# A change to a kernel

A Trainium2 kernel in raw Bass. Each change is traced through the code before it is run; then its result is given, and at the end why.

## The inputs

From the reference program:

~~~python
D_MODEL = 1024
BATCH = 1
SEQ = 1024
DEPTH = 1
DEC_BATCH = 8
DEC_SEQ = 1
PAST_LEN = 2048
PAGE_SIZE = 128
HEAD_DIM = 64
RET_WIDTH = D_MODEL // 2
RET_HEADS = RET_WIDTH // HEAD_DIM
NSA_WIDTH = D_MODEL - RET_WIDTH
NSA_HEADS = NSA_WIDTH // HEAD_DIM
NSA_KV_HEADS = 2
NSA_GROUP = NSA_HEADS // NSA_KV_HEADS
KV_WIDTH = NSA_KV_HEADS * HEAD_DIM
MIX_WIDTH = RET_WIDTH + NSA_WIDTH
N_BRANCH = 3
IN_SPLITS = (RET_WIDTH, RET_WIDTH, RET_WIDTH, RET_WIDTH, NSA_WIDTH,
             KV_WIDTH, KV_WIDTH, KV_WIDTH, KV_WIDTH, KV_WIDTH, KV_WIDTH,
             NSA_HEADS * N_BRANCH)
IN_WIDTH = 4 * RET_WIDTH + NSA_WIDTH + 6 * KV_WIDTH + NSA_HEADS * N_BRANCH
D_FF = 4 * D_MODEL
CMP_BLOCK = 64
CMP_HIDDEN = HEAD_DIM
N_SELECT = 16
WINDOW = 512
Q_BLOCK = 128
RET_CHUNK = 128
ROPE_BASE = 10000.0
EPS = 1e-6
NEG = -1e30
SCALE = HEAD_DIM ** -0.5
kernel_name = 'hymba_retnet_nsa_step'
~~~

The reference program's inputs, by name, type and shape:

~~~text
x_prompt: float32 [1, 1024, 1024]
x_sample: float32 [8, 1, 1024]
state_ret: float32 [1, 8, 8, 64, 64]
cache_cmp_k: float32 [1, 160, 128, 2, 64]
cache_cmp_v: float32 [1, 160, 128, 2, 64]
cache_sel_k: float32 [1, 160, 128, 2, 64]
cache_sel_v: float32 [1, 160, 128, 2, 64]
cache_win_k: float32 [1, 8, 512, 2, 64]
cache_win_v: float32 [1, 8, 512, 2, 64]
page_table: int32 [8, 16]
ln_pre_mix: float32 [1, 1024]
w_in: float32 [1, 1024, 3352]
ret_gn_w: float32 [1, 512]
cmp_pos_k: float32 [1, 64, 64]
cmp_w1_k: float32 [1, 64, 64, 64]
cmp_w2_k: float32 [1, 64, 64]
cmp_pos_v: float32 [1, 64, 64]
cmp_w1_v: float32 [1, 64, 64, 64]
cmp_w2_v: float32 [1, 64, 64]
w_o: float32 [1, 1024, 1024]
ln_post_mix: float32 [1, 1024]
ln_pre_ffn: float32 [1, 1024]
w_up: float32 [1, 1024, 4096]
w_down: float32 [1, 4096, 1024]
ln_post_ffn: float32 [1, 1024]
~~~

## The kernel

This version passes the check below. Parts that the changes do not touch are left out, as marked.

~~~python
import math
from contextlib import ExitStack
import numpy as np
import concourse.bass as bass
from concourse import mybir
ALU = mybir.AluOpType
ACT = mybir.ActivationFunctionType
AX = mybir.AxisListType
F32 = mybir.dt.float32
F32R = mybir.dt.float32r
BF16 = mybir.dt.bfloat16
I32 = mybir.dt.int32
P = 128
D_MODEL, SEQ, DEC = 1024, 1024, 8
HD = 64
RH, NH, G, R = 8, 8, 2, 4
PAST, PAGE, WIN = 2048, 128, 512
# ... lines 18 to 23 left out
TOK = SEQ + DEC
# ... lines 25 to 32 left out
CP = 40
_COLS = [("ident", P), ("perm", P), ("center", P), ("ones", P), ("causal", P), ("winlow", P),
         ("cos", TOK), ("sin", TOK), ("inner", RH * P), ("qdec", 4 * P), ("kdec", RH), ("cdec", 4),
         ("gamma", 4), ("cmpbias", NB * CP), ("cmpvalid", NB * CP),
         ("headmean2", 2)]
_DEC_COLS = [("ownblocks", DEC * G * NBLK), ("ownrow", DEC), ("earlier", NBLK * NBLK), ("headrows", ROWS)]
def _places(columns):
    at, o = {}, 0
    for name, width in columns:
        at[name] = (o, o + width)
        o += width
    return at, o
CO, CW = _places(_COLS)
DO, DW = _places(_DEC_COLS)
def constants():
    main, decoded = np.zeros((P, CW), np.float32), np.zeros((ROWS, DW), np.float32)
    def put(name, a):
        a = np.asarray(a, np.float32)
        c, (lo, hi) = (main, CO[name]) if name in CO else (decoded, DO[name])
        c[:a.shape[0], lo:hi] = a.reshape(a.shape[0], hi - lo)
# ... lines 53 to 78 left out
    place = np.arange(CP)
# ... lines 80 to 83 left out
    row = np.arange(ROWS)
    own = row[:, None] // R == np.arange(DEC * G)[None, :]
# ... lines 86 to 88 left out
    put("earlier", np.broadcast_to(nu[None, None, :] < nu[None, :, None], (ROWS, NBLK, NBLK)))
    put("ownrow", row[:, None] // NH == np.arange(DEC)[None, :])
    put("headrows", row[:, None] // R == row[None, :] // R)
# ... lines 92 to 111 left out
class Memory:
    def __init__(self, nc):
# ... lines 114 to 121 left out
        self.ident_bf = self.place("ident_bf", [P, P], BF16, o + 1280)
        self.causal_bf = self.place("causal_bf", [P, P], BF16, o + 1536)
# ... lines 124 to 134 left out
        self.hi = self.place("act_hi", [P, KT, TOK], F32R, o)
        self.lo = self.place("act_lo", [P, KT, TOK], F32R, o + KT * T1)
        o += 70208
        self.N = o
        self.nqT = self.place("nqT", [P, 4, TOK], F32, o)
# ... lines 140 to 148 left out
        lo = (base + CO["cos"][0] * 4 + 31) // 32 * 32
        self.kcsT = self.place("cmp_kT_decoded", [HD, 4 * P], F32, lo)
        self.kcpT = self.place("cmp_kT_prompt", [P, G, CP], F32, lo + 2048)
        self.vcs = self.place("cmp_v_decoded", [P, 4, P], F32, lo + 2400 - 32)
        self.vcp = self.place("cmp_v_prompt", [CP, P], F32, lo + 4416)
        self.tables = lo
# ... lines 155 to 160 left out
    def c(self, name, rows=P):
        lo, hi = CO[name]
        return self.const[0:rows, lo:hi]
# ... lines 164 to 170 left out
class Stream:
    def __init__(self, ctx, m, ps, x_hi=None, x_lo=None):
        self.m, self.ps = m, ps
        self.x_hi, self.x_lo = x_hi or m.hi, x_lo or m.lo
# ... lines 175 to 197 left out
    def multiply_chunk(self, pe, n, t):
# ... lines 199 to 202 left out
        cols = slice(t * TN, (t + 1) * TN)
        matmul3(pe, self.ps[:, t, 0:TN], self.m.whi[n % 2], self.m.wlo[n % 2], self.x_hi[:, :, cols],
                self.x_lo[:, :, cols]).then_inc(self.tile_done, 1)
    def multiply(self, pe, n, slot, x_hi=None, x_lo=None):
# ... lines 207 to 209 left out
        for t in range(3):
            pe.wait_ge(self.bank_free, n * 3 + (t + 1))
            cols = slice(t * TN, (t + 1) * TN)
# ... lines 213 to 215 left out
    def tiles(self, eng, n):
        for t in range(3):
            eng.wait_ge(self.tile_done, n * 3 + (6 + t + 1))
            yield t, slice(t * TN, (t + 1) * TN), self.ps[:, t, 0:TN]
    def evacuated(self, n, t):
        return n * 3 + (3 + t + 1)
def stage_prepare(nc, m, ps, io):
    with Stage(nc, "prep") as ctx:
# ... lines 224 to 235 left out
        sums = m.small[:, 0:NB + 1]
        rstd = m.small[:, 16:16 + NB + 1]
        units = [(kt, h) for h in range(3) for kt in range(KT)]
        def span(h):
            return (slice(0, 512), slice(512, 1024), slice(SEQ, TOK))[h]
# ... lines 241 to 261 left out
        def _(act):
# ... lines 263 to 277 left out
            for u, (kt, h) in enumerate(units):
                act.wait_ge(turned, u + 1)
                cols = span(h)
                act.activation(m.hi[:, kt, cols], ps[:, u % 6, 0:cols.stop - cols.start], ACT.Copy,
                               scale=m.lnT[:, kt:kt + 1]).then_inc(hi_done, 1)
        @block.vector
        def _(dve):
            for h in range(2):
                part = slice(4 * h, 4 * h + 4)
# ... lines 287 to 299 left out
            for u, (kt, h) in enumerate(units):
                dve.wait_ge(hi_done, u + 1)
                cols = span(h)
                dve.scalar_tensor_tensor(m.lo[:, kt, cols], ps[:, u % 6, 0:cols.stop - cols.start],
                                         m.lnT[:, kt:kt + 1], m.hi[:, kt, cols].bitcast(F32),
                                         ALU.mult, ALU.subtract).then_inc(lo_done, 1)
            dve.wait_ge(const_loaded, 16)
            for dst, name in ((m.ident_bf, "ident"), (m.causal_bf, "causal"), (m.winlow_bf, "winlow")):
# ... lines 308 to 326 left out
def stage_project(nc, m, ps, io):
    with Stage(nc, "proj") as ctx:
# ... lines 329 to 332 left out
        qT = [m.place(f"ret_qT{i}", [P, TOK], F32, at) for i, at in enumerate(sets)]
        kT = [m.place(f"ret_kT{i}", [P, TOK], F32, at + T1) for i, at in enumerate(sets)]
        vT = [m.place(f"ret_vT{i}", [P, TOK], F32, at + 2 * T1) for i, at in enumerate(sets)]
        sq = [m.place(f"ret_squares{i}", [P, TOK], F32, at + T1) for i, at in enumerate(sets)]
# ... lines 337 to 373 left out
        def chunk(t):
            return slice(t * TN, (t + 1) * TN)
        def blocks(tile):
# ... lines 377 to 383 left out
        def _(pe):
# ... lines 385 to 421 left out
            def scores(j, pair):
                if pair:
                    pe.wait_ge(scores_masked, 4 * j + pair)
                for b in range(2):
                    cols = slice((2 * pair + b) * P, (2 * pair + b + 1) * P)
                    for h in range(2):
                        rows = slice(h * HD, (h + 1) * HD)
                        last = pe.matmul(ps[:, 3 + h, b * P:(b + 1) * P], kT[j % 2][rows, cols], qT[j % 2][rows, cols], start=True, stop=True)
                last.then_inc(scores_made, 1)
            def dec_out(j):
                pe.wait_ge(state_made, 8 * j + 8)
                for b in range(DEC):
                    for h in range(2):
                        rows = slice(h * HD, (h + 1) * HD)
# ... lines 436 to 438 left out
            def outputs(j, pair):
# ... lines 440 to 444 left out
                for b in range(2):
                    i = 2 * pair + b
                    for h in range(2):
                        rows = slice(h * HD, (h + 1) * HD)
# ... lines 449 to 461 left out
            def variance(j, first, end):
                pe.wait_ge(squared, 3 * j + (2 if end <= 5 else 3))
                for i in range(first, end):
# ... lines 465 to 526 left out
        def _(act):
# ... lines 528 to 531 left out
            for turn, slot in slots:
# ... lines 533 to 535 left out
                if turn == 4:
                    evacuate(n, t, m.nqT[:, n - NQ0, :], scale=SCALE)
# ... lines 538 to 544 left out
                if slot == 0:
                    act.wait_ge(v_turned, j + 1)
                    act.activation(v_tok[:], blocks(ps[:, 6:8, :]), ACT.Copy).then_inc(v_copied, 1)
                elif slot == 1:
# ... lines 549 to 551 left out
                    for h in range(2):
                        cols = slice(h * HD, (h + 1) * HD)
                        act.activation(k_tok[:, :, cols], blocks(ps[:, 6:8, :])[:, :, cols], ACT.Copy,
# ... lines 555 to 566 left out
                elif slot == 11:
# ... lines 568 to 570 left out
                    for e, (part, wide) in enumerate(((rs[:, 0:2 * NB], vT[j % 2][:, 0:SEQ].rearrange("p (a f) -> p a f", f=HD)),
                                                      (rs[0:DEC, 2 * NB:], kv_dec[:, 0, :].rearrange("p (a f) -> p a f", f=HD)))):
                        act.wait_ge(rstd_ready, 2 * j + e + 1)
                        act.activation(wide, part.unsqueeze(2).broadcast_to(list(wide.shape)), ACT.Copy).then_inc(rstd_wide, 1)
# ... lines 575 to 584 left out
        def _(dve):
# ... lines 586 to 597 left out
            def decay_q(j):
# ... lines 599 to 601 left out
                dve.tensor_tensor(qd[:].rearrange("p (b n) -> p b n", n=P), qT[j % 2][:, 0:SEQ].rearrange("p (b n) -> p b n", n=P),
                                  m.c("qdec")[:, j * P:(j + 1) * P].unsqueeze(1).broadcast_to([P, NB, P]),
                                  ALU.mult).then_inc(q_decayed, 1)
            def make_diag(j):
                dve.wait_ge(dec_copied, j + 1)
                dve.tensor_tensor(v_diag[:], kv_dec[:, 1:2, :].broadcast_to([DEC, DEC, P]),
                                  m.c("ident")[0:DEC, 0:DEC].unsqueeze(2).broadcast_to([DEC, DEC, P]),
# ... lines 609 to 622 left out
            def make_dec_state(j):
                dve.wait_ge(state_loaded, 32 * j + 32)
                dve.wait_ge(outer_made, j + 1)
                for h in range(2):
                    rows = slice(h * HD, (h + 1) * HD)
                    dve.scalar_tensor_tensor(s_new[rows], s_in[rows], m.c("gamma")[rows, j:j + 1],
                                             blocks(ps[rows, 3:5, :])[:, :, rows], ALU.mult, ALU.add).then_inc(dec_state, 1)
            def mask(j, pair):
# ... lines 631 to 633 left out
                dve.tensor_tensor(aT[pair % 2][:], ps[:, 3:5, 0:2 * P].rearrange("p a (b n) -> p a b n", n=P),
                                  m.c("inner")[:, j * 2 * P:(j + 1) * 2 * P].rearrange("p (a n) -> p a n", n=P).unsqueeze(2)
                                  .broadcast_to([P, 2, 2, P]), ALU.mult).then_inc(scores_masked, 1)
# ... lines 637 to 650 left out
            def norm(j):
                dve.wait_ge(rstd_turned, j + 1)
                dve.wait_ge(gated, 3 * j + 3)
                for cols, bank in ((slice(SEQ, TOK), 5), (slice(0, 512), 3), (slice(512, SEQ), 4)):
# ... lines 655 to 686 left out
            for c in range(7):
# ... lines 688 to 699 left out
                src = blocks(ps[:, 3:5, :])
# ... lines 701 to 709 left out
        def _(pool):
            def load_state(j):
                for h in range(2):
                    rows = slice(h * HD, (h + 1) * HD)
                    pool.dma_start(s_in[rows], s_src[2 * j + h].rearrange("d b e -> d b e")).then_inc(state_loaded, 16)
            load_state(0)
            for j in range(4):
                pool.wait_ge(state_made, 8 * j + 8)
                for h in range(2):
                    rows = slice(h * HD, (h + 1) * HD)
                    pool.dma_start(p_dst[2 * j + h], states[rows, NB - 1, rows]).then_inc(state_stored, 16)
                pool.wait_ge(dec_state, 2 * j + 2)
                for h in range(2):
                    rows = slice(h * HD, (h + 1) * HD)
# ... lines 724 to 729 left out
            for c, (tile, name) in enumerate(outs):
                pool.wait_ge(feat_copied, 2 * c + 2)
                stored = sk_stored if c == 2 else rows_stored
                first = 0 if c < 4 else NB - WIN // P
                pool.dma_start(io[name + "_prompt"][0, 0].rearrange("(t p) g d -> p t (g d)", p=P),
                               tile[:, first:NB, :]).then_inc(stored, 16)
# ... lines 736 to 740 left out
def load_pages(nc, eng, table, first, count, cache, slab_page, sem):
    for i in range(0, count, 4):
        _, pages = nc.values_load_multi_w_load_instructions(
            table[0:1, first + i:first + i + 4], engines=[eng.engine], min_val=0, max_val=159,
# ... lines 745 to 747 left out
def stage_cache(nc, m, ps, io):
    with Stage(nc, "cache") as ctx:
# ... lines 750 to 768 left out
        A, W = m.A, m.M + 4 * TOK * 4
# ... lines 770 to 779 left out
        bias = m.small[:, 32:34]
# ... lines 781 to 807 left out
        def take(i):
            lo, hi = DO[i]
            return dc[:, lo:hi]
        ROUND_SHARES = {"sp": (0, 24), "act": (24, 24), "pool": (48, 16)}
        def load_round(eng, who, n):
            kv, r = rounds[n]
            first, count = ROUND_SHARES[who]
            load_pages(nc, eng, table, r * 64 + first, count, caches[kv],
                       lambda k: slabs[r][:, first + k:first + k + 1, :], pages_loaded[who][n])
        SHARES = {"sp": (0, 8), "act": (8, 4), "pool": (12, 4)}
        def load_batch(eng, who, to, name, b, loaded):
            first, count = SHARES[who]
            load_pages(nc, eng, table, b * NPG + first, count, io[f"cache_sel_{name}"][0],
                       lambda k: to[:, first + k:first + k + 1, :], loaded)
# ... lines 822 to 837 left out
        def wait_loaded(eng, loaded, at, times):
            for who, (_, count) in SHARES.items():
                eng.wait_ge(loaded[who][at], 16 * (count + (who == "pool")) * times)
# ... lines 841 to 868 left out
        def _(pool):
            pool.wait_ge(table_loaded, 16)
            load_round(pool, "pool", 0)
            pool.memset(m.kcpT[:], 0.0).then_inc(zeroed, 1)
# ... lines 873 to 885 left out
        def _(pe):
            def first_product(n):
# ... lines 888 to 898 left out
                for d in range(HD):
                    for h in range(2):
                        rows, to = slice(h * HD, (h + 1) * HD), (h + d) % 2
# ... lines 902 to 904 left out
            def second_product(n):
# ... lines 906 to 911 left out
                for h in range(2):
                    rows = slice(h * HD, (h + 1) * HD)
# ... lines 914 to 924 left out
            def score(n):
# ... lines 926 to 930 left out
                half = slice((c % 2) * ROWS, (c % 2 + 1) * ROWS)
# ... lines 932 to 993 left out
        def _(act):
# ... lines 995 to 998 left out
            for n, (kv, r) in enumerate(rounds):
# ... lines 1000 to 1016 left out
                for h in range(2):
                    src = ps[:, SECOND_BANK[h], :]
                    if kv == 0:
                        act.activation(m.kcsT[0:HD, (2 * r + h) * P:(2 * r + h + 1) * P], src[0:HD, 0:128], ACT.Copy, scale=0.5).then_inc(second_out, 1)
                        if r == 0:
                            for b in range(2):
                                act.activation(m.kcpT[b * HD:(b + 1) * HD, :, 32 * h:32 * h + NB],
# ... lines 1024 to 1030 left out
            act.activation(pc[:], pc[:], ACT.Exp, bias=col[:, 1:2], accum_out=col[:, 2:3]).then_inc(cmp_exp, 1)
# ... lines 1032 to 1040 left out
            act.activation(p[:, 0:PAST + 1], p[:, 0:PAST + 1], ACT.Exp, bias=col[:, 6:7], accum_out=col[:, 8:9]).then_inc(soft_exp, 1)
            act.wait_ge(soft_dve, 11)
            act.activation(p[:, PAST + 1:], p[:, PAST + 1:], ACT.Exp, bias=col[:, 7:8], accum_out=col[:, 9:10]).then_inc(soft_exp, 1)
# ... lines 1044 to 1054 left out
        def _(dve):
# ... lines 1056 to 1058 left out
            def gelu(n):
# ... lines 1060 to 1063 left out
                if r == 0:
                    dve.tensor_tensor(bias[:, kv:kv + 1], own[:, 144:145], other[:, 144:145], ALU.add).then_inc(bias_ready, 1)
                    dve.wait_ge(bias_ready, kv + 1)
                dve.scalar_tensor_tensor(xh[:, 0:w], own[:, 0:w], bias[:, kv:kv + 1], other[:, 0:w], ALU.add, ALU.add).then_inc(hidden_in, 1)
# ... lines 1068 to 1078 left out
            for h in range(NH):
                src = m.nqT[(h % 2) * HD:(h % 2 + 1) * HD, h // 2, SEQ:TOK]
# ... lines 1081 to 1089 left out
            for h in range(NH):
                g = h // R
                src = m.nqT[(h % 2) * HD:(h % 2 + 1) * HD, h // 2, SEQ:TOK]
# ... lines 1093 to 1096 left out
            def copy_k(first, last):
                for n in range(first, last):
# ... lines 1099 to 1110 left out
            step.done(dve.tensor_reduce(col[:, 0:1], pc[:], AX.X, ALU.max))
# ... lines 1112 to 1125 left out
            step.done(dve.tensor_reduce(imp[:, 0, :].rearrange("p (h q) -> p h q", h=2),
                                        halves[:].rearrange("p (h b q g) -> p h q b g", h=2, b=4, g=G), AX.XY, ALU.add))
# ... lines 1128 to 1132 left out
            mine = imp[:, 1, :].unsqueeze(2).broadcast_to([ROWS, NBLK, NBLK])
            others = imp[:, 1, :].unsqueeze(1).broadcast_to([ROWS, NBLK, NBLK])
# ... lines 1135 to 1139 left out
            step.done(dve.tensor_tensor(eq[:], eq[:], take("earlier").rearrange("p (i j) -> p i j", j=NBLK), ALU.mult))
# ... lines 1141 to 1145 left out
            step.done(dve.tensor_reduce(imp[:, 2, :], gt[:], AX.X, ALU.add))
# ... lines 1147 to 1153 left out
            for c in (0, 2, 1, 3):
                cols = slice(c * 512, (c + 1) * 512)
# ... lines 1156 to 1158 left out
                soft.done(dve.tensor_tensor(p[:, cols].rearrange("p (q h t) -> p q h t", q=4, h=2),
                                            scores.rearrange("p (q h t) -> p q h t", q=4, h=2),
                                            imp[:, 3, :].rearrange("p (h q) -> p q h", h=2)[:, 4 * c:4 * c + 4].unsqueeze(3)
                                            .broadcast_to([ROWS, 4, 2, CB]), ALU.add))
# ... lines 1163 to 1167 left out
            soft.done(dve.tensor_reduce(col[:, 4:5], p[:, 0:PAST + 1], AX.X, ALU.max))
            soft.fence(dve)
            soft.done(dve.tensor_scalar(col[:, 6:7], col[:, 4:5], -1.0, None, ALU.mult))
            soft.done(dve.tensor_reduce(col[:, 5:6], p[:, PAST + 1:], AX.X, ALU.max))
            soft.fence(dve)
            soft.done(dve.tensor_scalar(col[:, 7:8], col[:, 5:6], -1.0, None, ALU.mult))
            soft.done(dve.tensor_scalar(pc[:], pc[:], gates[:, 0:1], None, ALU.mult))
            for w, cols in enumerate((slice(0, PAST + 1), slice(PAST + 1, PAST + WIN + 2))):
                dve.wait_ge(soft_exp, w + 1)
                soft.done(dve.reciprocal(col[:, 10 + w:11 + w], col[:, 8 + w:9 + w]))
                soft.fence(dve)
                soft.done(dve.tensor_scalar(p[:, cols], p[:, cols], col[:, 10 + w:11 + w], gates[:, 1 + w:2 + w], ALU.mult, ALU.mult))
                soft.fence(dve)
                soft.done(dve.tensor_scalar(pn[:, w, :], take("ownrow"), p[:, cols.stop - 1:cols.stop], None, ALU.mult))
            out = Steps(out_dve)
            for i in range(2):
                dve.wait_ge(odd_out, i + 1)
                out.done(dve.tensor_tensor(o_sum[:, 4 * i:4 * i + 4, :], o_odd[:, 4 * i:4 * i + 4, :],
                                           ps[0:ROWS, 5 + i, :].rearrange("p (b f) -> p b f", f=P), ALU.add))
            out.fence(dve)
            out.done(dve.tensor_tensor(o_sum[:], o_sum[:], take("ownrow").unsqueeze(2).broadcast_to([ROWS, DEC, P]), ALU.mult))
            out.fence(dve)
            out.done(dve.tensor_reduce(o_row[:], o_sum[:].rearrange("p b f -> p f b"), AX.X, ALU.add))
            out.fence(dve)
            out.done(dve.tensor_tensor(o_row[:], o_row[:], ps[0:ROWS, 4, 0:P], ALU.add))
            dve.wait_ge(out_turned, 1)
            for h in range(NH):
                g = h // R
                dve.tensor_copy(m.mixT[(h % 2) * HD:(h % 2 + 1) * HD, 4 + h // 2, SEQ:TOK],
                                ps[g * HD:(g + 1) * HD, 3, h:ROWS:NH]).then_inc(placed, 1)
def stage_attend(nc, m, ps, io):
    with Stage(nc, "att") as ctx:
        s = ctx.semaphore
        casts, sel_scores, win_scores, maxima = s("casts"), s("sel_scores"), s("win_scores"), s("maxima")
        exps, coef, scaled = s("exps"), s("coef"), s("scaled")
        k_hi, k_lo, q_hi, q_lo, half_out = s("k_hi"), s("k_lo"), s("q_hi"), s("q_lo"), s("half_out")
        turned, copied = s("turned"), s("copied")
        cmp_turned, cmp_copied, out_made, out_copied = s("cmp_turned"), s("cmp_copied"), s("out_made"), s("out_copied")
        PW = SEQ + WIN + P + CP
        p = [m.place(f"att_p{i}", [P, PW], F32, m.ring + 6816 * i) for i in range(3)]
        pcm = [m.place(f"att_p_cmp{i}", [P, R, CP], F32, m.ring + 20448 + 640 * i) for i in range(2)]
        col = m.place("att_columns", [P, 3, 12], F32, m.ring + 21728)
        bias_bf = m.place("att_cmp_bias", [P, NB, CP], BF16, m.ring + 21888)
        q_split = [m.place(f"att_q_split{i}", [P, NH // 2, 2, P], F32R, m.A + 57344 + 4096 * i) for i in range(2)]
        half = m.place("att_out_half", [HD, 4, P], F32, m.A + 65536)
        tok = (NB + 1) * P * 4
        o = m.N + 8 * TOK * 4
        sel_hi = m.place("sel_kT_hi", [P, G, SEQ], F32R, o)
        win_hi = m.place("win_kT_hi", [P, G, SEQ], F32R, o + 4 * tok)
        sel_lo = m.place("sel_kT_lo", [P, G, TOK], F32R, m.N + 4 * TOK * 4)
        win_lo = m.place("win_kT_lo", [P, G, TOK], F32R, m.N + 6 * TOK * 4)
        pT = [m.place(f"att_pT{i}", [P, 13, R, P], F32, m.A + 26624 * i) for i in range(2)]
        pcT = [m.place(f"att_p_cmpT{i}", [CP, R, P], F32, m.A + 53248 + 2048 * i) for i in range(2)]
        steps = [(i, g, r) for i in range(NB) for g in range(G) for r in range(R)]
        KW = WIN // P + 1
        def window(i):
            return max(0, i - KW + 1), i + 1
        groups, first_group = [], []
        for k, (i, g, r) in enumerate(steps):
            n = i + 1 + min(i + 1, KW)
            first_group.append(len(groups))
            groups += [(k, a, min(a + 4, n)) for a in range(0, n, 4)]
        first_group.append(len(groups))
        def block_cols(i, a):
            return slice(a * P, (a + 1) * P) if a <= i else slice(SEQ + (a - i - 1) * P, SEQ + (a - i) * P)
        block = ctx.enter_context(nc.Block())
        @block.tensor
        def _(pe):
            def keys(bank, g, a, w, hi, lo, q):
                for n, k in enumerate((hi, lo)):
                    if w == P:
                        last = pe.matmul(ps[:, bank, 0:2 * P].rearrange("p (a n) -> p a n", n=P), q,
                                         k[:, g, a:a + P].unsqueeze(1).broadcast_to([P, 2, P]), start=(n == 0), stop=(n == 1))
                    else:
                        last = pe.matmul(ps[:, bank, 0:w], q, k[:, g, a:a + w], start=(n == 0), stop=(n == 1))
                return last
            def sel_keys(k):
                i, g, r = steps[k]
                h = g * R + r
                q = q_split[i % 2][:, h // 2, h % 2, :]
                if g == 0 and r == 0:
                    pe.wait_ge(q_lo, 2 * i + 2)
                if k:
                    pe.wait_ge(exps, 3 * k - 2)
                for a in range(0, (i + 1) * P, 512):
# ... lines 1253 to 1258 stand in the diff
                q = q_split[i % 2][:, h // 2, h % 2, :]
                if k:
# ... lines 1261 to 1278 stand in the diff
                for n in range(first_group[k], first_group[k + 1]):
                    _, a, b = groups[n]
                    if n >= 2:
                        pe.wait_ge(copied, n - 1)
                    for x in range(a, b):
                        last = pe.transpose(ps[:, 4 + n % 2, (x - a) * P:(x - a + 1) * P], p[k % 3][:, block_cols(i, x)], m.c("ident"))
                    last.then_inc(turned, 1)
                if r == R - 1:
                    grp = k // R
                    if grp >= 2:
                        pe.wait_ge(out_copied, 2 * (grp - 1))
                    for x in range(R):
                        last = pe.transpose(ps[0:CP, 6 + grp % 2, x * P:(x + 1) * P], pcm[grp % 2][:, x, :], m.c("ident"))
                    last.then_inc(cmp_turned, 1)
            def output(grp, part):
                i, g, _ = steps[grp * R]
                n = i + 1 + min(i + 1, KW)
                lo, _ = window(i)
                if part == 0:
                    pe.wait_ge(copied, first_group[(grp + 1) * R])
                    pe.wait_ge(cmp_copied, grp + 1)
                rows = slice(g * HD, (g + 1) * HD)
                out = [ps[e * HD:(e + 1) * HD, 6 + grp % 2, :] for e in range(2)]
                pairs = (n + 2) // 2
                first, end = 2 * (pairs * part // 4), min(2 * (pairs * (part + 1) // 4), n + 1)
                for y in range(first, end):
                    if y == 0:
                        last = pe.matmul(out[1], m.vcp[:, rows], pcT[grp % 2][:], start=True, stop=False)
                    else:
                        x = y - 1
                        v = m.sv_tok[:, x, rows] if x <= i else m.wv_tok[:, lo + x - i - 1, rows]
                        last = pe.matmul(out[x % 2], v, pT[grp % 2][:, x, :, :], start=(x == 0), stop=(x >= n - 2))
                if part == 3:
                    last.then_inc(out_made, 1)
            pe.wait_ge(casts, 1)
            pe.wait_ge(k_lo, 2)
            for k in range(len(steps) + 6):
                if k < len(steps):
                    sel_keys(k)
                if 2 <= k < len(steps) + 2:
                    turn(k - 2)
                if k < len(steps):
                    other_keys(k)
                if k >= R + 2:
                    output((k - 2) // R - 1, (k - 2) % R)
        @block.scalar
        def _(act):
            def split_q(i):
                for e in range(2):
                    rows = slice(e * HD, (e + 1) * HD)
                    act.activation(q_split[i % 2][rows, :, e, :], m.nqT[rows, :, i * P:(i + 1) * P], ACT.Copy).then_inc(q_hi, 1)
            act.activation(sel_hi[:], m.selkT[:, :, 0:SEQ], ACT.Copy).then_inc(k_hi, 1)
            act.activation(win_hi[:], m.winkT[:, :, 0:SEQ], ACT.Copy).then_inc(k_hi, 1)
            split_q(0)
            for k in range(len(steps) + 2):
                if k % 8 == 2 and k // 8 + 1 < NB:
                    split_q(k // 8 + 1)
                if k >= 2:
                    t = k - 2
                    for n in range(first_group[t], first_group[t + 1]):
                        _, a, b = groups[n]
                        act.wait_ge(turned, n + 1)
                        if t % R == 0 and t // R >= 2:
                            act.wait_ge(out_made, t // R - 1)
                        act.activation(pT[(t // R) % 2][:, a:b, t % R, :],
                                       ps[:, 4 + n % 2, 0:(b - a) * P].rearrange("p (a n) -> p a n", n=P), ACT.Copy).then_inc(copied, 1)
                    if t % R == R - 1:
                        grp = t // R
                        act.wait_ge(cmp_turned, grp + 1)
                        act.activation(pcT[grp % 2][:], ps[0:CP, 6 + grp % 2, :].rearrange("p (a n) -> p a n", n=P), ACT.Copy).then_inc(cmp_copied, 1)
                if k < len(steps):
                    i, g, r = steps[k]
                    grp = k // R
                    if k >= 3:
                        act.wait_ge(turned, first_group[k - 2])
                    if k >= 2 * R and r == 0:
                        act.wait_ge(cmp_turned, grp - 1)
                    c = col[:, k % 3, :]
                    act.wait_ge(maxima, 3 * k + 1)
                    w = (i + 1) * P
                    act.activation(p[k % 3][:, 0:w], ps[:, 0:2, :].rearrange("p a n -> p (a n)")[:, 0:w], ACT.Exp,
                                   bias=c[:, 1:2], accum_out=c[:, 4:5]).then_inc(exps, 1)
                    act.wait_ge(maxima, 3 * k + 3)
# ... lines 1362 to 1368 stand in the diff
            def split_q(i):
                for e in range(2):
                    rows, other = slice(e * HD, (e + 1) * HD), slice((1 - e) * HD, (2 - e) * HD)
                    dve.wait_ge(q_hi, 2 * i + e + 1)
                    dve.tensor_tensor(q_split[i % 2][other, :, e, :], m.nqT[rows, :, i * P:(i + 1) * P],
                                      q_split[i % 2][rows, :, e, :].bitcast(F32), ALU.subtract).then_inc(q_lo, 1)
            def add_halves(grp):
                i, g, _ = steps[grp * R]
                dve.wait_ge(out_made, grp + 1)
                if grp:
                    dve.wait_ge(out_copied, 2 * grp)
                dve.tensor_copy(half[:], ps[HD:P, 6 + grp % 2, :].rearrange("p (a n) -> p a n", n=P)).then_inc(half_out, 1)
                dve.wait_ge(half_out, grp + 1)
                for e in range(2):
                    dve.tensor_tensor(m.mixT[e * HD:(e + 1) * HD, 4 + 2 * g:6 + 2 * g, i * P:(i + 1) * P],
                                      ps[0:HD, 6 + grp % 2, :].rearrange("p (a e n) -> p e a n", e=2, n=P)[:, e],
                                      half[:].rearrange("p (a e) n -> p e a n", e=2)[:, e], ALU.add).then_inc(out_copied, 1)
            dve.tensor_copy(bias_bf[:], m.c("cmpbias").rearrange("p (a n) -> p a n", n=CP)).then_inc(casts, 1)
            for n, (k, hi, lo) in enumerate(((m.selkT, sel_hi, sel_lo), (m.winkT, win_hi, win_lo))):
                dve.wait_ge(k_hi, n + 1)
                dve.tensor_tensor(lo[:, :, 0:SEQ], k[:, :, 0:SEQ], hi[:].bitcast(F32), ALU.subtract).then_inc(k_lo, 1)
            split_q(0)
            for k in range(len(steps) + 2):
                if k < len(steps):
                    i, g, r = steps[k]
                    c = col[:, k % 3, :]
                    dve.wait_ge(sel_scores, k + 1)
                    if k >= 3:
                        dve.wait_ge(scaled, 3 * (k - 2))
                    dve.tensor_reduce(c[:, 1:2], ps[:, 0:2, :].rearrange("p a n -> p (a n)")[:, 0:(i + 1) * P], AX.X, ALU.max, negate=True).then_inc(maxima, 1)
                if 1 <= k <= len(steps):
                    t = k - 1
                    i, g, r = steps[t]
                    h = g * R + r
                    c = col[:, t % 3, :]
                    dve.wait_ge(exps, 3 * (t + 1))
                    dve.reciprocal(c[:, 6:9], c[:, 3:6]).then_inc(coef, 1)
                    dve.wait_ge(coef, 2 * t + 1)
                    dve.tensor_tensor(c[:, 9:12], c[:, 6:9], m.gate_tok[:, i, 3 * h:3 * h + 3], ALU.mult).then_inc(coef, 1)
                    dve.wait_ge(coef, 2 * t + 2)
                    w = (i + 1) * P
                    dve.tensor_scalar(p[t % 3][:, 0:w], p[t % 3][:, 0:w], c[:, 10:11], None, ALU.mult).then_inc(scaled, 1)
                    w = min(i + 1, KW) * P
                    dve.tensor_scalar(p[t % 3][:, SEQ:SEQ + w], p[t % 3][:, SEQ:SEQ + w], c[:, 11:12], None, ALU.mult).then_inc(scaled, 1)
                    pc = pcm[(t // R) % 2][:, r, :]
                    dve.scalar_tensor_tensor(pc, pc, c[:, 9:10], m.c("cmpvalid")[:, i * CP:(i + 1) * CP], ALU.mult, ALU.mult).then_inc(scaled, 1)
                if k % 8 == 3 and k // 8 + 1 < NB:
                    split_q(k // 8 + 1)
                if k < len(steps):
                    i, g, r = steps[k]
# ... lines 1419 to 1425 stand in the diff
            add_halves(len(steps) // R - 1)
def rstd_tiles(m, ps, bank, acc, rep, sums_in, spread, mean_in, root, ready):
    def pe_part(pe):
        for t in range(3):
            sums_in(pe, t)
            pe.matmul(ps[:, bank + t, 0:TN], m.c("ones"), acc[:, t * TN:(t + 1) * TN], start=True, stop=True).then_inc(spread, 1)
    def dve_part(dve):
        for t in range(3):
            dve.wait_ge(spread, t + 1)
            dve.tensor_scalar(rep[:, t * TN:(t + 1) * TN], ps[:, bank + t, 0:TN], 1.0 / D_MODEL, EPS, ALU.mult,
                              ALU.add).then_inc(mean_in, 1)
        for t in range(3):
            dve.wait_ge(root, t + 1)
            dve.reciprocal(rep[:, t * TN:(t + 1) * TN], rep[:, t * TN:(t + 1) * TN]).then_inc(ready, 1)
    def act_part(act):
        for t in range(3):
            act.wait_ge(mean_in, t + 1)
            act.activation(rep[:, t * TN:(t + 1) * TN], rep[:, t * TN:(t + 1) * TN], ACT.Sqrt).then_inc(root, 1)
    return pe_part, act_part, dve_part
def stage_mix(nc, m, ps, io, h_rows):
    with Stage(nc, "mix") as ctx:
        s = ctx.semaphore
        w = Stream(ctx, m, ps)
        mix_hi, mix_lo = s("mix_hi"), s("mix_lo")
        x_loaded, xs_loaded = s("x_loaded"), s("xs_loaded")
        squared, summed = s("squared"), s("summed")
        spread1, mean1, root1, ready1 = s("spread1"), s("mean1"), s("root1"), s("ready1")
        x_turned, normed, h_ready, h_squared, h_summed = s("x_turned"), s("normed"), s("h_ready"), s("h_squared"), s("h_summed")
        cleared, n_hi, n_lo, h_stored = s("cleared"), s("n_hi"), s("n_lo"), s("h_stored")
        hT = m.place("mixed_then_h", [P, KT, TOK], F32, m.M)
        x = m.place("x_rows_again", [P, NB, D_MODEL], F32, m.N)
        xs = m.place("x_decoded_again", [DEC, D_MODEL], F32, m.N + 32768)
        o = m.N + 36864
        acc = m.place("square_sums", [P, TOK], F32, o)
        rep = m.place("rstd_everywhere", [P, TOK], F32, o + 4128)
        sq = [m.place(f"squares{i}", [P, TN], F32, o + 8256 + 1376 * i) for i in range(3)]
        acc2 = m.h_squares = m.place("h_square_sums", [P, TOK], F32, o + 12384)
        tmp = [m.place(f"h_squares{i}", [P, 512], F32, o + 16512 + 2048 * i) for i in range(3)]
        src = io["w_o"][0].rearrange("(kt p) n -> p kt n", p=P)
        units = [(kt, h) for h in (2, 0, 1) for kt in range(KT)]
        CH = KT
        def span(h):
            return (slice(0, 512), slice(512, 1024), slice(SEQ, TOK))[h]
        pe_rstd1, act_rstd1, dve_rstd1 = rstd_tiles(m, ps, 3, acc, rep, lambda pe, t: pe.wait_ge(summed, 3 * KT + 3),
                                                    spread1, mean1, root1, ready1)
        block = ctx.enter_context(nc.Block())
        @block.sync
        def _(sp):
            with sp.Fori(0, CH // 2) as i:
                for t in range(2):
                    w.load(sp, i * 2 + t, t, src[:, :, bass.ds(i * (2 * P) + t * P, P)])
            for kt in range(KT):
                sp.wait_ge(h_ready, 2 * KT + kt + 1)
                sp.dma_start(h_rows[:, kt], hT[:, kt, :]).then_inc(h_stored, 16)
            sp.wait_ge(h_stored, 16 * KT)
        @block.tensor
        def _(pe):
            w.start(pe)
            pe.wait_ge(mix_lo, KT)
            with pe.Fori(0, CH // 2) as i:
                for t in range(2):
                    w.multiply(pe, i * 2 + t, t)
            pe_rstd1(pe)
            pe.wait_ge(x_loaded, 16)
            pe.wait_ge(xs_loaded, 16)
            for u, (kt, h) in enumerate(units):
                if u >= 2:
                    pe.wait_ge(h_ready, u - 1)
                if h < 2:
                    for i in range(4):
                        last = pe.transpose(ps[:, 6 + u % 2, i * P:(i + 1) * P], x[:, 4 * h + i, kt * P:(kt + 1) * P], m.c("ident"))
                else:
                    last = pe.transpose(ps[:, 6 + u % 2, 0:DEC], xs[:, kt * P:(kt + 1) * P], m.c("ident")[0:DEC, 0:DEC])
                last.then_inc(x_turned, 1)
        @block.gpsimd
        def _(pool):
            pool.wait_ge(w.lo_ready, 4)
            pool.dma_start(x[:], io["x_prompt"][0].rearrange("(t p) d -> p t d", p=P)).then_inc(x_loaded, 16)
            pool.dma_start(xs[:], io["x_sample"][:, 0, :]).then_inc(xs_loaded, 16)
            pool.memset(acc2[:], 0.0).then_inc(cleared, 1)
# ... lines 1506 to 1513 left out
        def _(act):
            for kt in range(KT):
                act.activation(m.hi[:, kt, :], m.mixT[:, kt, :], ACT.Copy).then_inc(mix_hi, 1)
# ... lines 1517 to 1532 left out
            for u, (kt, h) in enumerate(units):
                cols = span(h)
                act.wait_ge(h_ready, u + 1)
                act.activation(m.hi[:, kt, cols], hT[:, kt, cols], ACT.Copy, scale=m.lnT[:, 16 + kt:17 + kt]).then_inc(n_hi, 1)
# ... lines 1537 to 1540 left out
        def _(dve):
            w.start_loads(dve)
            dve.sem_inc(summed, 3)
            for kt in range(KT):
                dve.wait_ge(mix_hi, kt + 1)
                dve.tensor_tensor(m.lo[:, kt, :], m.mixT[:, kt, :], m.hi[:, kt, :].bitcast(F32), ALU.subtract).then_inc(mix_lo, 1)
            w.reduce_lo(dve, 0, 0, 0)
            def add_squares(n):
                for t in range(3):
                    cols = slice(t * TN, (t + 1) * TN)
# ... lines 1551 to 1565 left out
            def reduce_h(u):
# ... lines 1567 to 1569 left out
                dve.scalar_tensor_tensor(m.lo[:, kt, cols], hT[:, kt, cols], m.lnT[:, 16 + kt:17 + kt],
                                         m.hi[:, kt, cols].bitcast(F32), ALU.mult, ALU.subtract).then_inc(n_lo, 1)
# ... lines 1572 to 1581 left out
def stage_mlp(nc, m, ps, io, h_rows):
    with Stage(nc, "mlp") as ctx:
# ... lines 1584 to 1639 left out
        def _(act):
            w.round_hi(act, 0, 0, 0)
            act_rstd(act)
            def up_chunk(q, i, t):
                w.round_hi(act, n_up(q, i, t + 1), 1 - t, q * 8 + (i + t))
                for x in range(3):
                    cols = slice(x * TN, (x + 1) * TN)
# ... lines 1647 to 1652 left out
            def down_chunk(q, i, t, last):
                if not last:
                    w.round_hi(act, n_down(q, i, t + 1), 1 - t, q * 8 + (i + (4 + t)))
                if isinstance(q, int):
                    for x in range(3):
                        act.wait_ge(w.bank_free, n_down(q, i, t) * 3 + (3 + x + 1))
                        act.wait_ge(y_summed, i * 6 + (3 * t + x + 1))
                        act.activation(f[x][:], tile_of(y, i, t, slice(x * TN, (x + 1) * TN)), ACT.Square).then_inc(y_squared, 1)
# ... lines 1661 to 1679 left out
        def _(dve):
# ... lines 1681 to 1686 left out
            def up_chunk(q, i, t):
                w.reduce_lo(dve, n_up(q, i, t + 1), 1 - t, q * 8 + (i + t))
                for x in range(4):
# ... lines 1690 to 1692 left out
                    if x:
                        cols = slice((x - 1) * TN, x * TN)
# ... lines 1695 to 1705 left out
def stage_out(nc, m, ps, io):
    with Stage(nc, "out") as ctx:
# ... lines 1708 to 1713 left out
        rows = m.place("y_rows", [P, NB, D_MODEL], F32, m.M)
# ... lines 1715 to 1717 left out
        HALVES = (slice(0, SEQ // 2), slice(SEQ // 2, TOK))
# ... lines 1719 to 1755 left out
        def _(pe):
            pe_rstd(pe)
            for u, (b, c) in enumerate(units):
# ... lines 1759 to 1761 left out
                cols = slice(b * P, (b + 1) * P) if b < NB else slice(SEQ, TOK)
# ... lines 1763 to 1770 left out
        ps = ctx.enter_context(nc.psum_tensor("psum", [P, 8, 512], F32))
# ... lines 1772 to 1809 left out
~~~

## The check

Each version is built for the chip and then run in the instruction-level simulator with its race detector on. The run must end, and the outputs must be finite and agree with the reference within bounds. A version can fail by a data race, a semaphore race, a deadlock, NaN or inf, wrong values, a read of memory that it has not written, or a refusal by the build. The simulator fills memory that was never written with NaN and refuses most reads of bytes that still belong to an earlier tile.

## Change 1, to the kernel above

~~~diff
--- before.py
+++ after.py
@@ -1253,6 +1253,19 @@
                     keys(a // 512, g, a, min(512, (i + 1) * P - a), sel_hi, sel_lo, q)
                 pe.matmul(ps[:, i // 4, (i % 4) * P:(i % 4 + 1) * P], m.ident_bf[:], m.causal_bf[:], start=False, stop=True,
                           skip_group_check=True).then_inc(sel_scores, 1)
+            def group_blocks(i, g):
+                blocks = slice(256, 256 + R * CP)
+                def head(x, first):
+                    rows = slice((x % 2) * HD, (x % 2 + 1) * HD)
+                    return pe.matmul(ps[:, 3, 256 + x * CP:256 + (x + 1) * CP], m.nqT[rows, (g * R + x) // 2, i * P:(i + 1) * P],
+                                     m.kcpT[rows, g, :], start=first, stop=True, skip_group_check=True)
+                for x in (0, 2):
+                    head(x, i < KW - 1 and x == 0)
+                pe.matmul(ps[:, 3, blocks].rearrange("p (a n) -> p a n", n=CP), m.ident_bf[:],
+                          bias_bf[:, i, :].unsqueeze(1).broadcast_to([P, R, CP]), start=False, stop=True, skip_group_check=True)
+                for x in (1, 3):
+                    last = head(x, False)
+                return last
             def other_keys(k):
                 i, g, r = steps[k]
                 h = g * R + r
@@ -1261,18 +1274,16 @@
                     pe.wait_ge(exps, 3 * k)
                 lo, hi = window(i)
                 for a in range(lo, hi, 4):
-                    keys(2 + (a - lo) // 4, g, a * P, min(hi - a, 4) * P, win_hi, win_lo, q)
+                    last = keys(2 + (a - lo) // 4, g, a * P, min(hi - a, 4) * P, win_hi, win_lo, q)
                     if a == lo and i >= KW - 1:
                         pe.matmul(ps[:, 2, 0:P], m.ident_bf[:], m.winlow_bf[:], start=False, stop=True, skip_group_check=True)
                     if a + 4 >= hi:
                         at = hi - 1 - lo
-                        pe.matmul(ps[:, 2 + at // 4, (at % 4) * P:(at % 4 + 1) * P], m.ident_bf[:], m.causal_bf[:],
+                        last = pe.matmul(ps[:, 2 + at // 4, (at % 4) * P:(at % 4 + 1) * P], m.ident_bf[:], m.causal_bf[:],
                                   start=False, stop=True, skip_group_check=True)
-                rows = slice((h % 2) * HD, (h % 2 + 1) * HD)
-                pe.matmul(ps[:, 3, 256:256 + CP], m.nqT[rows, h // 2, i * P:(i + 1) * P], m.kcpT[rows, g, :],
-                          start=(i < KW - 1), stop=True, skip_group_check=True)
-                pe.matmul(ps[:, 3, 256:256 + CP], m.ident_bf[:], bias_bf[:, i, :], start=False, stop=True,
-                          skip_group_check=True).then_inc(win_scores, 1)
+                if r == 0:
+                    last = group_blocks(i, g)
+                last.then_inc(win_scores, 1)
             def turn(k):
                 i, g, r = steps[k]
                 pe.wait_ge(scaled, 3 * (k + 1))
@@ -1362,7 +1373,7 @@
                     w = min(i + 1, KW) * P
                     act.activation(p[k % 3][:, SEQ:SEQ + w], ps[:, 2:4, :].rearrange("p a n -> p (a n)")[:, 0:w], ACT.Exp,
                                    bias=c[:, 2:3], accum_out=c[:, 5:6]).then_inc(exps, 1)
-                    act.activation(pcm[grp % 2][:, r, :], ps[:, 3, 256:256 + CP], ACT.Exp, bias=c[:, 0:1],
+                    act.activation(pcm[grp % 2][:, r, :], ps[:, 3, 256 + r * CP:256 + (r + 1) * CP], ACT.Exp, bias=c[:, 0:1],
                                    accum_out=c[:, 3:4]).then_inc(exps, 1)
         @block.vector
         def _(dve):
@@ -1419,7 +1430,7 @@
                     c = col[:, k % 3, :]
                     dve.wait_ge(win_scores, k + 1)
                     dve.tensor_reduce(c[:, 2:3], ps[:, 2:4, :].rearrange("p a n -> p (a n)")[:, 0:min(i + 1, KW) * P], AX.X, ALU.max, negate=True).then_inc(maxima, 1)
-                    dve.tensor_reduce(c[:, 0:1], ps[:, 3, 256:256 + CP], AX.X, ALU.max, negate=True).then_inc(maxima, 1)
+                    dve.tensor_reduce(c[:, 0:1], ps[:, 3, 256 + r * CP:256 + (r + 1) * CP], AX.X, ALU.max, negate=True).then_inc(maxima, 1)
                 if k % R == 2 and k >= 2 * R + 2:
                     add_halves(k // R - 2)
             add_halves(len(steps) // R - 2)
~~~

### Trace

1. The diff, hunk by hunk.
   - Hunk 1 adds `group_blocks(i, g)` on PE. It writes PSUM bank 3, columns 256 to 415 (`R * CP` = 160), reading `nqT`, `kcpT`, `ident_bf` and `bias_bf`.
   - Hunk 2, in `other_keys`, assigns `last` from `keys` and the causal matmul. It removes the per-step compressed matmul and bias, calls `group_blocks` when `r == 0`, and puts the `win_scores` increment on `last`.
   - Hunk 3 has ACT's compressed Exp read columns `256 + r * CP`.
   - Hunk 4 has DVE's compressed maximum read the same columns.

2. Names and shapes in hunk 1. `KW` = 512 // 128 + 1 = 5, `R` = 4, `CP` = 40.
   - Head x writes 256+40x to 295+40x: 256, 296, 336, 376, ending at 416 of 512, so inside bank 3.
   - The window keys reach bank 3 only when a = lo + 4. There w == P and the output is columns 0 to 255, which is disjoint.
   - The bias matmul streams `bias_bf[:, i, :]` repeated four times, N = 160, bf16 by bf16, into a contiguous fp32 output. That is below 512 columns, and a repeated moving read is only a step of 0 in a free dimension.

3. Does head x read the right query and key? The removed line used h = g*4 + r, rows by h % 2 and tile h // 2. Since 4g is even, (4g + x) % 2 = x % 2, and `(g * R + x) // 2` matches. For g=1, x=3: h=7, rows 64 to 127, tile 3, as before. `kcpT[rows, g, :]` keeps its indexing. `bias_bf` is written before `casts` rises, and PE starts with `pe.wait_ge(casts, 1)`. Each operand is the one used earlier, only read up to three steps sooner.

4. Is the query block available for all four heads at r = 0? These matmuls read `nqT`, not `q_split`. `nqT` occupies m.N to m.N + 4*TOK*4, and the nearest stage tensor, `sel_lo`, starts exactly at that end. The printed attend code only reads `nqT`, so the earlier read meets no writer.

5. Written bits, first trip: k=0, i=0, r=0. Window keys fill bank 2 only.
   - `head(0, True)` has `start=True`, because i < 4 and x == 0. It clears bank 3's bits and writes 256 to 295.
   - `head(2, False)` finds its bits clear and overwrites 336 to 375.
   - The bias matmul adds on the columns of heads 0 and 2, and overwrites those of heads 1 and 3 with the bias.
   - `head(1, False)` and `head(3, False)` find bits set and add onto the bias.

   All four end as product plus bias. The odd heads have the addends in the other order; a zero bias is exact and a large negative mask swamps the product either way.

6. Written bits, middle trip: i=4, g=0, r=0, k=32. Here `i < KW - 1` is false, so no head has `start=True`. Would stale bits from the group at k=28 cause adding onto old scores? Before `group_blocks`, lo=0 and hi=5, and the second trip is a=4. `keys(3, ...)` issues `start=(n == 0)` into bank 3 columns 0 to 255. The Trainium skill's page on PSUM says such a matmul clears the bits of the whole 2 KiB bank on the quadrants written, whichever bytes it writes. M is 128, so all four quadrants are cleared. Heads 0 and 2 then overwrite, as in step 5. The last group, k=60, i=7, lo=3, hi=8, takes the same path with a=7.

7. Do the scores survive to r = 3? For i < 4, steps r = 1 to 3 write bank 2 only. For i ≥ 4, each such step again runs `keys(3, ...)` with `start=True`, clearing the bits over 256 to 415. That page says only bits are cleared and unwritten bytes keep data that VectorE and ScalarE can read. The causal matmul lands at `(at % 4) * P` = 0 in bank 3. Nothing adds to 256 to 415 until the next group, whose bits are cleared first. So at k=35 head 3 still reads what k=32 wrote.

8. Different row tiles into one bank. Heads 0 and 2 use rows 0 to 63, heads 1 and 3 rows 64 to 127, all into bank 3; the PSUM page makes concurrent writes from different row tiles a collision. Does an even head sit beside an odd one? The issue order is 0, 2, bias, 1, 3. The bias matmul contracts all 128 rows and so uses both row tiles, standing between the pairs. Head 0 follows a full-height causal matmul. After head 3, PE goes to `output`, `sel_keys` or `turn`, writing banks 0, 1 and 4 to 7, so a K=40 value matmul beside head 3 hits another bank.

9. The `win_scores` count. Each step gives one increment.
   - With r = 0, `last` is head 3.
   - With r > 0, the final trip always satisfies `a + 4 >= hi` (hi − lo of 1 to 4 on trip one, 5 on trip two), so `last` is the causal matmul, the step's final PE write.

   Matmuls complete in program order according to the Trainium skill's TensorE page, so the count covers the earlier ones. DVE's `win_scores, k + 1` is still met once per step.

10. Can PE overwrite bank 3 while it is read? The compressed data now lives four steps. Rewriting at k=4 happens in `other_keys`, after `pe.wait_ge(exps, 3 * k)` = 12. ACT increments `exps` three times per step, the third on the compressed Exp, so 12 covers reads of steps 0 to 3. Those Exps follow `act.wait_ge(maxima, 3 * k + 3)`, so DVE's reads are also done. The same wait guards the bank 3 keys at r = 1 to 3 against the previous step. Without bank 3 writes, DVE and ACT remain apart: ACT's bank 3 Exps wait for both maxima, and DVE's next bank 3 read needs `win_scores` k+2, which PE gives only after exps 3(k+1).

11. Hunks 3 and 4, indices. In ACT's loop `r` comes from `steps[k]`, and the k ≥ 2 block does not rebind it. In DVE's loop `r` is rebound for t = k − 1, but `i, g, r = steps[k]` comes again before the changed reduction. `pcm[grp % 2][:, r, :]` keeps its index and waits, so written and read columns agree.

12. Weighing. The riskiest new access is the read at r = 3 with i ≥ 4, of columns whose bits later `start=True` keys have cleared; data outlives bits there, and `exps` at 3k orders the rewrite. The row-tile hazard is closed by the bias matmul between the pairs, and every group begins from cleared bits. No fault remains on the printed lines, so the forecast is that the run ends with agreeing outputs.

Verdict before the run: it passes the check (chance of passing: 93 in 100).

### Result

The version failed with a data race.

~~~text
PsumBankConflict: PSUM bank conflict (core 0): PE WRITE(psum) and the earlier PE WRITE(psum) both use PSUM bank 3, partitions 0-31, and nothing orders them: the earlier instruction is PE instruction #3491 and engine PE is only synchronized with PE instructions through #3483. PSUM collision: two Tensor Engine matmuls from different row tiles (stationary operands at SBUF partitions 0 and 64, tiling mode 64x128) write the same PSUM bank quadrant (partitions 0-127 and 0-127) without ordering. The PE array runs different row tiles of one tiling mode concurrently; on trn2 this is NRT error 1004 (PSUM_COLLISION) at 4 or more fp32 columns per matmul and silently wrong sums at 1-2 columns.
Prior Instruction I-9571 :  PE Matmult out=[dt.float32@psum_set+1872:[[4096, 128], [1, 40]]] in=[dt.float32@cmp_kT_prompt_75_set:[[80, 64], [1, 40]], dt.float32@nqT_65_set+1032:[[4128, 64], [1, 128]]] start_tensor_calc=False stop_tensor_calc=True tile_size=(64, 128) tile_position=(0, 0) 
Current Instruction I-9573 :  PE Matmult out=[dt.float32@psum_set+1832:[[4096, 128], [1, 40]]] in=[dt.float32@cmp_kT_prompt_75_set+5120:[[80, 64], [1, 40]], dt.float32@nqT_65_set+264192:[[4128, 64], [1, 128]]] start_tensor_calc=False stop_tensor_calc=True tile_size=(64, 128) tile_position=(64, 0) 
~~~

## Trying a fix

Step 8 names the hazard but wrongly takes the bias matmul as its cure. The prior write starts at 1872 = 3*512 + 336, head 2 at row 0. The current one starts at 1832 = 3*512 + 296, head 1 at row 64. At k=0 the printed PE order makes head 2 #3491; the PE is synchronized only through #3483, just before the first `sel_keys` matmul. The bias matmul between the pairs supplies position in the queue and no wait. The removed code wrote one head per step, and `exps` at 3k, which follows the earlier `win_scores`, ordered one step's head before the next. Moving four heads into `group_blocks` lost that wait. A repair needs completion of the even pair before head 1; an increment on the bias matmul covers both heads and preserves the accumulation order.

~~~diff
--- before.py
+++ after.py
@@ -1202,4 +1202,5 @@
         exps, coef, scaled = s("exps"), s("coef"), s("scaled")
         k_hi, k_lo, q_hi, q_lo, half_out = s("k_hi"), s("k_lo"), s("q_hi"), s("q_lo"), s("half_out")
+        even_heads = s("even_heads")
         turned, copied = s("turned"), s("copied")
         cmp_turned, cmp_copied, out_made, out_copied = s("cmp_turned"), s("cmp_copied"), s("out_made"), s("out_copied")
@@ -1263,5 +1264,7 @@
                     head(x, i < KW - 1 and x == 0)
                 pe.matmul(ps[:, 3, blocks].rearrange("p (a n) -> p a n", n=CP), m.ident_bf[:],
-                          bias_bf[:, i, :].unsqueeze(1).broadcast_to([P, R, CP]), start=False, stop=True, skip_group_check=True)
+                          bias_bf[:, i, :].unsqueeze(1).broadcast_to([P, R, CP]), start=False, stop=True,
+                          skip_group_check=True).then_inc(even_heads, 1)
+                pe.wait_ge(even_heads, i * G + g + 1)
                 for x in (1, 3):
                     last = head(x, False)
~~~

The bias matmul is the group's third write and completes after heads 0 and 2, so the wait orders both before heads 1 and 3. Groups run in the order i, then g, so the count is `i * G + g + 1`, ending at 16; each increment precedes its wait on PE, so no cycle arises. Head 0 of the next group follows `exps` at 3k. One semaphore is added. The remaining risk is the late read of scores whose bits were cleared. Chance of passing: 88 in 100.

The patched version passed the check.

The run confirms that the wait between the pairs clears the message and that scores kept to r = 3 still agree, the risk named in the forecast. The patch cures the fault: heads 1 and 3 start only after heads 0 and 2 have completed. It gives up any overlap of the bias matmul with head 1, and keeps the whole change. The patched version was not run on a chip.

## Why change 1 failed

The rule comes from the Trainium skill's PSUM page and the message: TensorE writes from different row tiles of one tiling mode may not be in one bank and quadrant together, and software must order them.

Harm on a chip was not tested: the page reports the collision as measured for two TensorE writes from different row tiles, and here a full-height matmul stands between them.

The trace in hindsight. Step 8 raised exactly this hazard and closed it wrongly: "The bias matmul contracts all 128 rows and so uses both row tiles, standing between the pairs." That a full-height matmul orders the two row tiles was assumed, while the PSUM page asks software to synchronize them. Step 12 repeated the claim, and its "No fault remains on the printed lines" fell with it.

The printed code showed the difference. Step 10 had already worked out that `pe.wait_ge(exps, 3 * k)` follows ACT's reads, so heads of different steps were separated by a semaphore round trip. `group_blocks` puts all four heads after at most one such wait, and at k=0 after none. The remark in step 8 that head 0 follows a full-height matmul has the same weak ground; what separates it from an earlier group's head 3 is the `exps` wait. The deciding steps 2, 6, 7 and 9, on addresses, written bits and the count, agree with the code. The patched version leaves all of these as they were.

To carry over. When matmuls from different row tiles of one tiling mode write one quadrant of a PSUM bank, check that a semaphore wait or an explicit drain separates them; gathering them from separate steps into one burst can lose that wait. A full-height matmul between them did not count as order for this checker.
